# A change to a kernel

A Trainium2 kernel in Tile for eight cores. Each change is traced through the code before it is run; then its result is given, and at the end why.

## The inputs

From the reference program:

~~~python
D_MODEL = 1024
BATCH = 1
SEQ = 1024
DEPTH = 1
GRID_W = 64
CTX_LEN = 256
HEAD_DIM = 64
DIFF_HEADS = 4
DIFF_V_DIM = 2 * HEAD_DIM
GQA_HEADS = 8
GQA_KV_HEADS = 2
MIX_WIDTH = DIFF_HEADS * DIFF_V_DIM + GQA_HEADS * HEAD_DIM
IN_SIZES = (DIFF_HEADS * 2 * HEAD_DIM, DIFF_HEADS * 2 * HEAD_DIM, DIFF_HEADS * DIFF_V_DIM,
            GQA_HEADS * HEAD_DIM, GQA_KV_HEADS * HEAD_DIM, GQA_KV_HEADS * HEAD_DIM)
IN_WIDTH = sum(IN_SIZES)
ROPE_THETA = 10000.0
Q_BLOCK = 128
N_EXPERTS = 64
N_GROUPS = 8
TOPK_GROUPS = 4
TOP_K = 8
EXPERT_DIM = 256
SHARED_DIM = 256
ROUTED_SCALE = 2.5
EXPERT_BLOCK = 256
N_MOD = 6
EPS = 1e-6
kernel_name = "hybrid_diffattn_gqa_moe_dit_block"
_drawn_inputs = setup_float32
def setup_float32(seed: int = 0) -> dict:
    key = jax.random.key(0)
    ks = jax.random.split(key, 32)
    f32 = jnp.float32
    def nrm(k, shape, scale):
        return jax.random.normal(k, shape, f32) * scale
    def gain(k, shape):
        return 1.0 + 0.1 * jax.random.normal(k, shape, f32)
    L, D = DEPTH, D_MODEL
    return {
        "x": nrm(ks[0], (BATCH, SEQ, D), 1.0),
        "c": nrm(ks[1], (BATCH, D), 1.0),
        "ctx": nrm(ks[2], (BATCH, CTX_LEN, D), 1.0),
        "c_ctx": nrm(ks[3], (D,), 1.0),
        "w_mod": nrm(ks[4], (L, D, N_MOD * D), D ** -0.5),
        "b_mod": nrm(ks[5], (L, N_MOD * D), 0.02),
        "g_pre_mix": gain(ks[6], (L, D)),
        "g_post_mix": gain(ks[7], (L, D)),
        "w_in": nrm(ks[8], (L, D, IN_WIDTH), D ** -0.5),
        "q_norm_g": gain(ks[9], (L, HEAD_DIM)),
        "k_norm_g": gain(ks[10], (L, HEAD_DIM)),
        "lambda_q1": nrm(ks[11], (L, HEAD_DIM), 0.1),
        "lambda_k1": nrm(ks[12], (L, HEAD_DIM), 0.1),
        "lambda_q2": nrm(ks[13], (L, HEAD_DIM), 0.1),
        "lambda_k2": nrm(ks[14], (L, HEAD_DIM), 0.1),
        "subln_g": gain(ks[15], (L, DIFF_V_DIM)),
        "w_out": nrm(ks[16], (L, MIX_WIDTH, D), MIX_WIDTH ** -0.5),
        "g_pre_ffn": gain(ks[17], (L, D)),
        "g_post_ffn": gain(ks[18], (L, D)),
        "w_router": nrm(ks[19], (L, D, N_EXPERTS), D ** -0.5),
        "router_bias": nrm(ks[20], (L, N_EXPERTS), 0.01),
        "w_exp_gate": nrm(ks[21], (L, N_EXPERTS, D, EXPERT_DIM), D ** -0.5),
        "w_exp_up": nrm(ks[22], (L, N_EXPERTS, D, EXPERT_DIM), D ** -0.5),
        "w_exp_down": nrm(ks[23], (L, N_EXPERTS, EXPERT_DIM, D), EXPERT_DIM ** -0.5),
        "w_sh_gate": nrm(ks[24], (L, D, SHARED_DIM), D ** -0.5),
        "w_sh_up": nrm(ks[25], (L, D, SHARED_DIM), D ** -0.5),
        "w_sh_down": nrm(ks[26], (L, SHARED_DIM, D), SHARED_DIM ** -0.5),
    }
def setup_float32(seed=0):
    import zlib
    import numpy as np
    out = dict(_drawn_inputs(seed))
    spreads = {}
    factors = {}
    for name, (base, spread) in spreads.items():
        noise = np.random.default_rng([zlib.crc32(name.encode()), seed]).standard_normal(out[name].shape)
        drawn = base * np.exp(spread * noise) if base else spread * noise
        out[name] = __import__('jax').numpy.asarray(drawn.astype(out[name].dtype))
    for name, factor in factors.items():
        out[name] = (out[name] * factor).astype(out[name].dtype)
    return out
def setup_inputs():
    return {k: jnp.asarray(v).astype(jnp.bfloat16) for k, v in setup_float32(0).items()}
~~~

## The kernel

This version passes the check below. Parts that the changes do not touch are left out, as marked.

~~~python
from contextlib import ExitStack
import numpy as np
import concourse.bass as bass
from concourse import mybir
BF = mybir.dt.bfloat16
FH = mybir.dt.float16
F32 = mybir.dt.float32
I32 = mybir.dt.int32
ACT = mybir.ActivationFunctionType
ALU = mybir.AluOpType
AX = mybir.AxisListType
ET = mybir.EngineType
RG = [list(range(8))]
EPS = 1e-6
NXB = 5
NXM = 8
NXW = 3
PADROWS = 128
BOUND = 480.0
NEARLY = 3
NMID = 6
DEPTH = 3
NP = 10
def input_shard_spec():
    return {}
# ... lines 26 to 42 left out
def kernel(tc, ins, outs):
    nc = tc.nc
    out = outs[0]
    es = ExitStack()
    with es:
        _body(tc, nc, ins, out, es)
def _body(tc, nc, ins, out, es):
    PE, DVE, SC, GP, SY = nc.tensor, nc.vector, nc.scalar, nc.gpsimd, nc.sync
# ... lines 51 to 58 left out
    iop_np = np.tile(np.arange(128, dtype=np.float32)[None] + 1, (128, 1))
# ... lines 60 to 64 left out
    c32 = np.concatenate([
        tokid,
        1025.0 + p_,
        np.tile(np.arange(8, dtype=np.float32)[None] * 8, (128, 1)),
# ... lines 69 to 73 left out
    pid_d = nc.inline_tensor(np.tile(np.arange(8, dtype=np.float32)[:, None], (1, 128)), name="pidtab")
    per = es.enter_context(tc.sbuf_pool(name="per", bufs=1))
    es_a = ExitStack()
    atp = es_a.enter_context(tc.sbuf_pool(name="atp", bufs=1))
    pp = es_a.enter_context(tc.sbuf_pool(name="pp", bufs=NP))
    dr = es.enter_context(tc.tile_pool(name="dr", bufs=1, space=bass.MemoryType.DRAM))
# ... lines 80 to 91 left out
    cv = fr.tile([128, 8, 2], BF, name="cv")
    wm1 = fx.tile([128, 8, 256], BF, name="wm1")
    bm1 = fr.tile([128, 2], BF, name="bm1")
    gpre = fr.tile([128, 8], BF, name="gpre")
    c16t = fr.tile([128, 640 + 2048], FH, name="c16t")
    cbft = per.tile([128, 256], BF, name="cbft")
    c32t = per.tile([128, c32.shape[1]], F32, name="c32t")
    qkg = fr.tile([128, 2], BF, name="qkg")
    wraw = fr.tile([128, 8, 448], BF, name="wraw")
    wm2 = fr.tile([128, 8, 512], BF, name="wm2")
    bm2 = fr.tile([128, 512], BF, name="bm2")
    gvec = fr.tile([128, 3, 1024], BF, name="gvec")
    gmx = fr.tile([128, 2, 64], BF, name="gmx")
    xown = atp.tile([128, 1024], BF, name="xown")
    sublc = atp.tile([128, 1], BF, name="sublc")
    rbias = per.tile([128, 64], BF, name="rbias")
    lamv = atp.tile([128, 4, 64], BF, name="lamv")
    wout = atp.tile([128, 8, 1024], BF, name="wout")
    wrt = per.tile([128, 8, 64], BF, name="wrt")
    wshg = per.tile([128, 8, 512], BF, name="wshg")
    wshd = per.tile([128, 2, 1024], BF, name="wshd")
    ident = per.tile([128, 128], FH, name="ident")
    tri = per.tile([128, 128], FH, name="tri")
    ones = per.tile([128, 128], FH, name="ones")
    iop = per.tile([128, 128], FH, name="iop")
    SC.dma_start(out=cv[:, :, 0], in_=ins["c"].rearrange("o (p k) -> p (o k)", p=128))
    xsb = []
    xsrc = [x_t[:, 2 * i:2 * i + 2, :] for i in range(4)] + [ctx_t]
    for i in range(5):
        xsb.append(xst.tile([128, 2, 1024], BF, name="xt"))
    def ldx(i):
        SY.dma_start(out=xsb[i][:], in_=xsrc[i][:, :, :])
# ... lines 124 to 126 left out
    SY.dma_start(out=c32t[:], in_=c32_d[:, :])
    with nc.allow_non_contiguous_dma(reason="small per-partition vectors"):
        SY.dma_start(out=bm1[:], in_=bmod[:, bass.ds(pid * 256, 256)].rearrange("o (g p) -> p (o g)", p=128))
        SY.dma_start(out=gpre[:], in_=ins["g_pre_mix"].rearrange("o (k p) -> p (o k)", p=128))
# ... lines 131 to 144 left out
    hd = dr.tile([1024 + PADROWS, 1024], FH, name="hd")
    acc = dr.tile([1024 + PADROWS, 1024], BF, name="acc")
    zt = atp.tile([128, 1024], BF, name="zt")
    GP.memset(zt[:], 0.0)
    ps_es = ExitStack()
    pmm = ps_es.enter_context(tc.psum_pool(name="pmm", bufs=1))
    ssp = pmm.tile([128, 512], F32, name="m0")
# ... lines 152 to 155 left out
    def bank_of(name):
        return pools[name[0]].tile([128, 512], F32, name=name)
# ... lines 158 to 160 left out
    V = atp.tile([128, 10, 194], FH, name="V")
    GP.memset(V[:, :, 0:1], 1.0)
    GP.memset(V[:, :, 193:194], 1.0)
    sall = fr.tile([128, 5, 4], F32, name="sall")
    DVE.memset(sall[:], 0.0)
    g32 = fr.tile([128, 2], F32, name="g32")
    DVE.memset(g32[0:64, :], 1.0)
    csil = fr.tile([128, 8, 2], FH, name="csil")
    epst = per.tile([128, 4], F32, name="epst")
    DVE.memset(epst[:], EPS)
    mhalf = per.tile([128, 4], F32, name="mhalf")
    GP.memset(mhalf[:], -0.5)
    dum = fr.tile([128, 4], F32, name="dum")
# ... lines 174 to 181 left out
    m1 = fr.tile([128, 2, 2], F32, name="m1")
    m1i = DVE.tensor_tensor(out=m1[:], in0=mp[:, 0:4].rearrange("p (g v) -> p g v", g=2),
                      in1=bm1[:].unsqueeze(2).to_broadcast([128, 2, 2]), op=ALU.add)
    w0 = SY.dma_start(out=xsb[2][:], in_=xsrc[2][:, :, :])
    ldx(3)
# ... lines 187 to 199 left out
    pidf = per.tile([128, 1], F32, name="pidf")
# ... lines 201 to 222 left out
    tc.add_manual_dep(w0.ins, m1i.ins.name, mybir.DependencyInfo(mybir.DependencyClass.Sync, mybir.DependencyReason.DATA),
                      reason="the exchange goes first")
    ev1 = fr.tile([128, 8, 4], F32, name="ev1")
    with tc.collective(replica_groups=RG, shared_outs=[ev1[:]], sems=1) as cc:
        (r,) = cc.sems
        n = cc.remote_dma_broadcast_einops(ev1[:], m1[:].rearrange("p a b -> p (a b)"), remote_sem=r,
                                           repeat="R p f -> S p R f")
        cc.wait_inc(r, n, acquire=[ev1[:]])
    shv = ev1[:, 0:4, :].rearrange("p r (g v) -> p (r g) v", g=2)
    scv = ev1[:, 4:8, :].rearrange("p r (g v) -> p (r g) v", g=2)
    xnT = fr.tile([128, 8, 1280], FH, name="xnT")
    ssx = fr.tile([128, 10], F32, name="ssx")
    rsx = fr.tile([128, 10], F32, name="rsx")
    junk = fx.tile([128, 1024], BF, name="junk")
    junk2 = fx.tile([128, 1024], BF, name="junk2")
    def xsq(i, j, act):
        t = 2 * i + j
        if act:
            SC.activation(junk[:], xsb[i][:, j, :], ACT.Square, accum_out=ssx[:, t:t + 1])
        else:
            DVE.tensor_tensor_reduce(out=junk2[:], in0=xsb[i][:, j, :], in1=xsb[i][:, j, :], op0=ALU.mult, op1=ALU.add,
                                     scale=1.0, scalar=0.0, accum_out=ssx[:, t:t + 1])
    def xr(i):
        sl = slice(2 * i, 2 * i + 2)
        SC.activation(rsx[:, sl], ssx[:, sl], ACT.Sqrt, scale=1.0 / 1024, bias=epst[:, 0:1])
    def xa(i):
        xsq(i, 0, True)
        xsq(i, 1, i == 3)
        xr(i)
    def xb(i):
        xrec(i)
        xt_(xn_(i))
    def xrec(i):
        sl = slice(2 * i, 2 * i + 2)
        DVE.reciprocal(rsx[:, sl], rsx[:, sl])
    def xn_(i):
        r = []
        for j in range(2):
            t = 2 * i + j
            xn = xnp.tile([128, 1024], FH, name="xn")
            DVE.tensor_scalar(xn[:], xsb[i][:, j, :], rsx[:, t:t + 1], None, ALU.mult)
            r.append((t, xn))
        return r
    def xt_(xns):
        for t, xn in xns:
            pt = psf.tile([128, 8, 128], FH, name="pt")
            for k in range(8):
                PE.transpose(pt[:, k, :], xn[:, k * 128:(k + 1) * 128], ident[:])
            pts.append((t, pt))
    pts = []
    def xc():
        while pts:
            xc1(SC.copy if pts[0][0] % 2 else DVE.tensor_copy)
    def xc1(f):
        t, pt = pts.pop(0)
        f(xnT[:, :, t * 128:(t + 1) * 128], pt[:])
    qT = atp.tile([128, 1024], FH, name="qT")
    kT = atp.tile([128, 1280], FH, name="kT")
    Wx = fr.tile([128, 8, 448], FH, name="Wx")
    Wc = fr.tile([128, 8, 320], FH, name="Wc")
    cosg, rotg = [], []
    qkb = fr.tile([128, 4], F32, name="qkb")
    F_ = [None] * 5
    C_ = {}
    def qM(i, bank, halves=(0, 1)):
        (dst, W, c0, bias, tok0, n, which, rope, slot) = CH[i]
        if 0 in halves:
            C_[i] = dict(p=bank_of(bank))
        for h in halves:
            for k in range(4 * h, 4 * h + 4):
                PE.matmul(C_[i]["p"][:, 0:n], lhsT=W[:, k, c0:c0 + 128], rhs=xnT[:, k, tok0:tok0 + n], start=(k == 0), stop=(k == 7))
    def qf(i):
        (dst, W, c0, bias, tok0, n, which, rope, slot) = CH[i]
        f = tmp.tile([128, 512], FH, name="f")
        SC.activation(f[:, 0:n], C_[i]["p"][:, 0:n], ACT.Identity, bias=bias)
        C_[i]["f"] = f
    def sq(i):
        (dst, W, c0, bias, tok0, n, which, rope, slot) = CH[i]
        f = C_[i]["f"]
        C_[i]["sq"] = tmp.tile([128, 512], BF, name="sq")
        DVE.tensor_tensor(out=C_[i]["sq"][:, 0:n], in0=f[:, 0:n], in1=f[:, 0:n], op=ALU.mult)
    def t1(i):
        (dst, W, c0, bias, tok0, n, which, rope, slot) = CH[i]
        C_[i]["t1"] = tmp.tile([128, 512], FH, name="t1")
        GP.tensor_tensor(out=C_[i]["t1"][:, 0:n], in0=C_[i]["f"][:, 0:n], in1=cosg[which][:, tok0:tok0 + n], op=ALU.mult)
    def rp(i, bank=None):
        (dst, W, c0, bias, tok0, n, which, rope, slot) = CH[i]
        if rope:
            C_[i]["rp"] = bank_of(bank)
            PE.matmul(C_[i]["rp"][:, 0:n], lhsT=rotg[which][:], rhs=C_[i]["f"][:, 0:n], start=True, stop=True)
        for t in range(n // 128):
            PE.matmul(ssp[:, 8 * slot + 2 * t:8 * slot + 2 * t + 2], lhsT=C_[i]["sq"][:, t * 128:(t + 1) * 128], rhs=blk2,
                      start=True, stop=True)
    def sv(i):
        nt, slot = CH[i][5] // 128, CH[i][8]
        return nt, slot, ssp[:, 8 * slot:8 * slot + 2 * nt].rearrange("p (t u) -> p t u", u=2)
    def qa(i):
        nt, slot, v = sv(i)
        C_[i]["q4"] = tmp.tile([128, 4], F32, name="q4")
        SC.activation(C_[i]["q4"][:, 0:nt], v[:, :, 1], ACT.Sqrt, scale=1.0 / 64, bias=epst[:, 0:1])
    def rec(i):
        nt, slot, v = sv(i)
        C_[i]["r4"] = tmp.tile([128, 4], FH, name="r4")
        with nc.allow_low_precision("q and k are held in float16"):
            DVE.reciprocal(C_[i]["r4"][:, 0:nt], C_[i]["q4"][:, 0:nt])
        DVE.tensor_copy(sall[:, slot, 0:nt], v[:, :, 0])
    def qp(i):
        nt, slot, v = sv(i)
        q4 = tmp.tile([128, 4], F32, name="q4")
        C_[i]["r4"] = tmp.tile([128, 4], FH, name="r4")
        DVE.tensor_scalar(q4[:, 0:nt], v[:, :, 1], 1.0 / 64, EPS, ALU.mult, ALU.add)
        GP.tensor_tensor(out=C_[i]["r4"][:, 0:nt], in0=q4[:, 0:nt], in1=mhalf[:, 0:nt], op=ALU.pow)
        DVE.tensor_copy(sall[:, slot, 0:nt], v[:, :, 0])
    def t2(i):
        (dst, W, c0, bias, tok0, n, which, rope, slot) = CH[i]
        c = C_[i]
        d = dst[:, tok0:tok0 + n]
        if rope:
            t2 = tmp.tile([128, 512], FH, name="t2")
            DVE.tensor_tensor(out=t2[:, 0:n], in0=c["rp"][:, 0:n], in1=sinT[:, tok0:tok0 + n], op=ALU.mult)
            DVE.tensor_tensor(out=d, in0=c["t1"][:, 0:n], in1=t2[:, 0:n], op=ALU.add)
        else:
            DVE.tensor_scalar(d, c["f"][:, 0:n], g32[:, which:which + 1], None, ALU.mult)
    def qr(i, bank):
        F = bank_of(bank)
        for t in range(CH[i][5] // 128):
            PE.matmul(F[:, t * 128:(t + 1) * 128], lhsT=C_[i]["r4"][:, t:t + 1].to_broadcast([128, 128]), rhs=ident[:],
                      start=True, stop=True)
        C_[i]["F"] = F
    def qz(i):
        (dst, W, c0, bias, tok0, n, which, rope, slot) = CH[i]
        d = dst[:, tok0:tok0 + n]
        DVE.tensor_tensor(out=d[64:128, :], in0=d[64:128, :], in1=C_[i]["F"][64:128, 0:n], op=ALU.mult)
    def v_mm(t):
        W, off, v = (Wx, 256, 0) if t < 8 else (Wc, 128, 1)
        p = C_["v"] = bank_of("m1")
        for u in range(2):
            for k in range(8):
                PE.matmul(p[:, u * 192:(u + 1) * 192], lhsT=xnT[:, k, (t + u) * 128:(t + u + 1) * 128], rhs=W[:, k, off:off + 192],
                          start=(k == 0), stop=(k == 7))
    def v_ev(t):
        DVE.tensor_tensor(out=V[:, t:t + 2, 1:193], in0=C_["v"][:, 0:384].rearrange("p (u c) -> p u c", u=2),
                          in1=vb[:, int(t >= 8), :].unsqueeze(1).to_broadcast([128, 2, 192]), op=ALU.add)
    CH = {
# ... lines 367 to 372 left out
    def warm(n):
        w = bank_of("x0")
        for i in range(n):
            PE.matmul(w[:], lhsT=wm1[:, 0, 0:128], rhs=wm1[:, 0:2, :].rearrange("p k n -> p (k n)"), start=True, stop=True)
# ... lines 377 to 380 left out
    sc1 = fr.tile([128, 8, 2], F32, name="sc1")
    DVE.scalar_tensor_tensor(sc1[:], scv, 1.0, gpre[:].unsqueeze(2).to_broadcast([128, 8, 2]), ALU.add, ALU.mult)
    sh16 = fr.tile([128, 8, 2], FH, name="sh16")
# ... lines 384 to 410 left out
    def scale_W(eng, W, w0, r0, n, v, ks):
        for k in ks:
            if eng is GP:
                GP.tensor_scalar(W[:, k, w0:w0 + n], wraw[:, k, r0:r0 + n], sc1[:, k, v:v + 1], 0.0, ALU.mult, ALU.add)
            else:
                DVE.tensor_scalar(W[:, k, w0:w0 + n], wraw[:, k, r0:r0 + n], sc1[:, k, v:v + 1], None, ALU.mult)
    mix = atp.tile([128, 8, 128], FH, name="mix")
    mixg = atp.tile([128, 8, 64], FH, name="mixg")
    Ps, Os, at_es = {}, {}, ExitStack()
    def S(i):
        qc, kt = divmod(i, 10)
        s = pss.tile([128, 2, 512], F32, name="s")
        for u in range(2):
            PE.matmul(s[:, u, :], lhsT=kT[64 * u:64 * u + 64, kt * 128:(kt + 1) * 128],
                      rhs=qT[64 * u:64 * u + 64, qc * 512:(qc + 1) * 512], start=True, stop=True)
        Ps[i] = pp.tile([128, 2, 512], BF, name="P")
        SC.activation(Ps[i][:], s[:], ACT.Exp, scale=0.125)
    def O(i):
        qc, kt = divmod(i, 10)
        if kt == 0:
            Os[qc] = [bank_of(b)[:].rearrange("p (j c) -> p j c", j=2) for b in (("m0", "m1") if qc else ("o0", "o1"))]
        P = Ps.pop(i)
        for j in range(4):
            o = Os[qc][j // 2][:, j % 2, :]
            PE.matmul(o[:, 0:129], lhsT=P[:, 0, j * 128:(j + 1) * 128], rhs=V[:, kt, 0:129],
                      start=(kt == 0 and j % 2 == 0), stop=(kt == 9), skip_group_check=True)
            PE.matmul(o[:, 129:194], lhsT=P[:, 1, j * 128:(j + 1) * 128], rhs=V[:, kt, 129:194],
                      start=False, stop=(kt == 9), skip_group_check=True)
    def norm(qc):
        for h in range(2):
            o = Os[qc][h]
            rc = atp.tile([128, 2, 2], F32, name=f"rc{qc}{h}")
            sl = slice(4 * qc + 2 * h, 4 * qc + 2 * h + 2)
            DVE.reciprocal(rc[:, :, 0:1], o[:, :, 0:1])
            DVE.reciprocal(rc[:, :, 1:2], o[:, :, 193:194])
            DVE.tensor_tensor(out=mix[:, sl, :], in0=o[:, :, 1:129], in1=rc[:, :, 0:1].to_broadcast([128, 2, 128]), op=ALU.mult)
            DVE.tensor_tensor(out=mixg[:, sl, :], in0=o[:, :, 129:193], in1=rc[:, :, 1:2].to_broadcast([128, 2, 64]), op=ALU.mult)
# ... lines 448 to 452 left out
    for i in (1, 0):
        cg = fr.tile([128, 1024], FH, name=f"cosg{i}")
        rg = fr.tile([128, 128], FH, name=f"rotg{i}")
# ... lines 456 to 478 left out
    bvs = fr.tile([128, 4], FH, name="bvs")
# ... lines 480 to 498 left out
    vb = fr.tile([128, 2, 192], F32, name="vb")
# ... lines 500 to 516 left out
    def add_slots(pool, slots):
        for e in reversed(slots):
            wgu[e] = pool.tile([128, 8, 512], BF, name=f"wgu{e}")
            wd[e] = pool.tile([128, 2, 1024], BF, name=f"wd{e}")
    def load_expert(slot, ex):
        return [
            SY.dma_start(out=wgu[slot][:, :, 0:256], in_=weg[:, bass.ds(ex, 1)].rearrange("p e k n -> p (e k) n")),
            SY.dma_start(out=wgu[slot][:, :, 256:512], in_=weu[:, bass.ds(ex, 1)].rearrange("p e k n -> p (e k) n")),
            SY.dma_start(out=wd[slot][:], in_=wed[:, bass.ds(ex, 1)].rearrange("p e k n -> p (e k) n")),
        ]
    def after(later, earlier):
        tc.add_manual_dep(later.ins, earlier.ins.name,
                          mybir.DependencyInfo(mybir.DependencyClass.Sync, mybir.DependencyReason.DATA), reason="queue order")
    add_slots(es_l.enter_context(tc.sbuf_pool(name="late1", bufs=1, reuse_waits="tile", side="right")), range(NEARLY))
    load_expert(0, pid * 8)
    marks = per.tile([128, 4], F32, name="marks")
    def mark(c):
        return GP.memset(marks[:, c:c + 1], 0.0)
    def zero_acc(qs, first=None):
        for q in qs:
            d = SY.dma_start(out=accv[:, q, :], in_=zt[:])
            if first is not None:
                after(d, first)
# ... lines 540 to 583 left out
    m2c = fr.tile([128, 4], FH, name="m2c")
# ... lines 585 to 587 left out
    for g in range(4):
        PE.matmul(mp2[:, g * 128:(g + 1) * 128], lhsT=m2c[:, g:g + 1].to_broadcast([128, 128]), rhs=ident[:], start=True, stop=True)
    m2 = fr.tile([128, 512], FH, name="m2")
    m2i = DVE.tensor_tensor(out=m2[:], in0=mp2[:], in1=bm2[:], op=ALU.add)
    ev2 = atp.tile([128, 8, 512], FH, name="ev2")
    with tc.collective(replica_groups=RG, shared_outs=[ev2[:]], sems=1) as cc:
        (r,) = cc.sems
        n = cc.remote_dma_broadcast_einops(ev2[:], m2[:], remote_sem=r, repeat="R p f -> S p R f")
        cc.wait_inc(r, n, acquire=[ev2[:]])
    ev2v = ev2[:].rearrange("p (a b) f -> p a (b f)", a=4)
    G1 = atp.tile([128, 1024], FH, name="G1")
    S2 = atp.tile([128, 1024], FH, name="S2")
    G2 = per.tile([128, 1024], FH, name="G2")
    SH2 = ev2v[:, 1, :]
    for e in range(1, NEARLY):
        for d in load_expert(e, pid * 8 + e):
            after(d, m2i)
    SY.dma_start(out=hd[1024:, :], in_=zt[:].bitcast(FH))
    zero_acc(range(2))
    v_mm(6)
# ... lines 608 to 624 left out
    lm = atp.tile([128, 8], F32, name="lm")
    lj = atp.tile([128, 64], F32, name="lj")
    for i in range(2):
        DVE.tensor_tensor_reduce(out=lj[:], in0=lamv[:, 2 * i, :], in1=lamv[:, 2 * i + 1, :], op0=ALU.mult,
                                 op1=ALU.add, scale=1.0, scalar=0.0, accum_out=lm[:, i:i + 1])
    SC.activation(lm[:, 2:4], lm[:, 0:2], ACT.Exp)
    DVE.tensor_tensor(out=lm[:, 4:5], in0=lm[:, 2:3], in1=lm[:, 3:4], op=ALU.subtract)
    lam_init = 0.8 - 0.6
    DVE.tensor_scalar(lm[:, 5:6], lm[:, 4:5], lam_init, -1.0, ALU.add, ALU.mult)
    sub8 = atp.tile([128, 1], F32, name="sub8")
# ... lines 635 to 656 left out
    nq = fr.tile([128, 24], F32, name="nq")
    DVE.tensor_scalar(nq[:, 0:20], sall[:].rearrange("p a b -> p (a b)"), BOUND, None, ALU.is_ge)
    gm2 = fr.tile([128, 2], F32, name="gm2")
    DVE.tensor_reduce(out=gm2[:], in_=gmx[:], axis=AX.X, op=ALU.max, apply_absolute_value=True)
    DVE.tensor_tensor(out=gm2[:, 0:1], in0=gm2[:, 0:1], in1=gm2[:, 1:2], op=ALU.mult)
    DVE.tensor_scalar(nq[:, 20:21], gm2[:, 0:1], BOUND / 64.0, None, ALU.is_ge)
    bad16 = fr.tile([128, 1], FH, name="bad16")
    DVE.tensor_reduce(out=bad16[:], in_=nq[:, 0:21], axis=AX.X, op=ALU.max)
    bps = bank_of("o0")
    PE.matmul(bps[:, 0:1], lhsT=ones[:], rhs=bad16[:], start=True, stop=True)
    badi = per.tile([128, 1], I32, name="badi")
# ... lines 668 to 678 left out
    with tc.If(badv > 0):
        with ExitStack() as ea:
            pw = ea.enter_context(tc.sbuf_pool(name="slow", bufs=2, reuse_waits="tile"))
            ps1 = ea.enter_context(tc.psum_pool(name="sps", bufs=1))
            with tc.For_i(0, 8, 1) as qt:
                qs_ = pw.tile([128, 128], FH, name="qs")
                DVE.tensor_copy(qs_[:], qT[:, bass.ds(qt * 128, 128)])
                for u in range(2):
                    s = ps1.tile([128, 1280], F32, name="s")
# ... lines 688 to 690 left out
                    m = pw.tile([128, 2], F32, name="m")
                    DVE.reduce_max(m[:, 0:1], s[:], axis=AX.X)
                    DVE.tensor_scalar(m[:, 1:2], m[:, 0:1], -0.125, None, ALU.mult)
                    P = pw.tile([128, 1280], FH, name="P")
                    SC.activation(P[:], s[:], ACT.Exp, scale=0.125, bias=m[:, 1:2])
                    PT = pw.tile([128, 10, 128], FH, name="PT")
                    for h in range(2):
                        pt = ps1.tile([128, 5, 128], FH, name="pt")
# ... lines 699 to 702 left out
                    o = ps1.tile([128, 256], F32, name="o")
                    c0, w, sc, vc = (0, 128, 0, 1) if u == 0 else (129, 64, 64, 0)
                    for kt in range(10):
                        PE.matmul(o[:, 0:w + 1], lhsT=PT[:, kt, :], rhs=V[:, kt, c0:c0 + w + 1], start=(kt == 0), stop=(kt == 9))
                    DVE.reciprocal(m[:, 0:1], o[:, sc:sc + 1])
                    DVE.tensor_scalar((mixg if u else mix)[:, bass.ds(qt, 1), :].rearrange("p o f -> p (o f)"), o[:, vc:vc + w], m[:, 0:1], None, ALU.mult)
    es_mm = ExitStack()
    es_mm.enter_context(tc.manual_schedule(engines={ET.PE, ET.DVE, ET.Activation, ET.Pool, ET.SP}))
    pe_es = ExitStack()
    wk = pe_es.enter_context(tc.sbuf_pool(name="wk", bufs=1, reuse_waits="tile"))
    pb_es = ExitStack()
    psb = pb_es.enter_context(tc.psum_pool(name="psb", bufs=1))
    psa_es = ExitStack()
    ps = psa_es.enter_context(tc.psum_pool(name="ps2", bufs=1))
    st = per.tile([128, 24], F32, name="st")
    bank = psb.tile([128, 512], F32, name="tabbank")
    def warm(n):
        for _ in range(n):
            PE.matmul(bank[:], lhsT=identb, rhs=wshg[:, 0, :], start=True, stop=True)
    warm(1)
    SC.activation(st[:, 20:21], bank[:, 0:1], ACT.Sqrt, scale=0.0, bias=epst[:, 0:1])
    bank = psb.tile([128, 512], F32, name="tabbank")
    warm(5)
    mixall = atp.tile([128, 8, 128], FH, name="mixall")
    mixgall = atp.tile([128, 8, 64], FH, name="mixgall")
    with tc.collective(replica_groups=RG, shared_outs=[mixall[:], mixgall[:]], sems=1) as cc:
        (r,) = cc.sems
        n = cc.remote_dma_broadcast_einops(mixall[:], mix[:], remote_sem=r, rearrange="R p S f -> S p R f")
        n += cc.remote_dma_broadcast_einops(mixgall[:], mixg[:], remote_sem=r, rearrange="R p S f -> S p R f")
        mixed_out = mark(0)
        cc.wait_inc(r, n, acquire=[mixall[:], mixgall[:]])
    mv = mixall[:].rearrange("p (h u) f -> p h u f", u=2)
    pt = ps.tile([128, 8, 128], FH, name="ptm")
    mixT = wk.tile([128, 8, 128], FH, name="mixT")
    for k in range(4, 8):
        PE.transpose(pt[:, k, :], mixgall[:, 2 * k - 8:2 * k - 6, :].rearrange("p a b -> p (a b)"), ident[:])
    dd = wk.tile([128, 4, 128], F32, name="dd")
    for h in (0, 2):
        ddi = DVE.scalar_tensor_tensor(dd[:, h:h + 2, :], mv[:, h:h + 2, 1, :], lm[:, 5:6], mv[:, h:h + 2, 0, :], ALU.mult, ALU.add)
    queue = []
    for e in range(NEARLY, NMID):
        for d in load_expert(e, pid * 8 + e):
            after(d, mixed_out)
    sqj = wk.tile([128, 512], BF, name="sqj")
    for h in range(2):
        SC.activation(sqj[:, 0:128], dd[:, h, :], ACT.Square, accum_out=st[:, h:h + 1])
        DVE.tensor_tensor_reduce(out=sqj[:, 128:256], in0=dd[:, 2 + h, :], in1=dd[:, 2 + h, :], op0=ALU.mult, op1=ALU.add,
                                 scale=1.0, scalar=0.0, accum_out=st[:, 2 + h:3 + h])
    SC.activation(st[:, 4:8], st[:, 0:4], ACT.Sqrt, scale=1.0 / 128, bias=epst[:, 0:1])
    SC.copy(mixT[:, 4:8, :], pt[:, 4:8, :])
    DVE.reciprocal(st[:, 4:8], st[:, 4:8])
    hf = [slice(0, 512), slice(512, 1024)]
    ao = [ps.tile([128, 512], F32, name=f"ao{h}") for h in range(2)]
    warm(4)
    mixed = wk.tile([128, 4, 128], FH, name="mixed")
    ptd = ps.tile([128, 4, 128], FH, name="ptn")
    for h in range(2):
        for k in range(4, 8):
            PE.matmul(ao[h][:], lhsT=mixT[:, k, :], rhs=wout[:, k, hf[h]], start=(k == 4), stop=False)
        if h == 0:
            for g in range(4):
                DVE.tensor_scalar(mixed[:, g, :], dd[:, g, :], st[:, 4 + g:5 + g], None, ALU.mult)
                PE.transpose(ptd[:, g, :], mixed[:, g, :], ident[:])
            DVE.tensor_copy(mixT[:, 0:4, :], ptd[:])
    aG = wk.tile([128, 1024], F32, name="aG")
    x1 = per.tile([128, 1024], F32, name="x1")
    x1S = aG
    h2 = wk.tile([128, 1024], FH, name="h2")
    for h in range(2):
        for k in range(4):
            PE.matmul(ao[h][:], lhsT=mixT[:, k, :], rhs=woutd[:, k, hf[h]], start=False, stop=(k == 3))
        SC.activation(sqj[:], ao[h][:], ACT.Square, accum_out=st[:, 8 + h:9 + h])
        DVE.tensor_tensor(out=aG[:, hf[h]], in0=ao[h][:], in1=G1[:, hf[h]], op=ALU.mult)
    def rstd(c):
        DVE.tensor_tensor(out=st[:, c:c + 1], in0=st[:, c:c + 1], in1=st[:, c + 1:c + 2], op=ALU.add)
        SC.activation(st[:, c + 1:c + 2], st[:, c:c + 1], ACT.Sqrt, scale=1.0 / 1024, bias=epst[:, 0:1])
        DVE.reciprocal(st[:, c + 2:c + 3], st[:, c + 1:c + 2])
        return st[:, c + 2:c + 3]
    r1 = rstd(8)
    warm(20)
    for h in range(2):
        DVE.scalar_tensor_tensor(x1[:, hf[h]], aG[:, hf[h]], r1, xown[:, hf[h]], ALU.mult, ALU.add)
        SC.activation(sqj[:], x1[:, hf[h]], ACT.Square, accum_out=st[:, 11 + h:12 + h])
    DVE.tensor_tensor(out=x1S[:, hf[0]], in0=x1[:, hf[0]], in1=S2[:, hf[0]], op=ALU.mult)
    DVE.tensor_tensor(out=st[:, 11:12], in0=st[:, 11:12], in1=st[:, 12:13], op=ALU.add)
    SC.activation(st[:, 12:13], st[:, 11:12], ACT.Sqrt, scale=1.0 / 1024, bias=epst[:, 0:1])
    SC.activation(st[:, 21:22], epst[:, 0:1], ACT.Sigmoid)
    DVE.tensor_tensor(out=x1S[:, hf[1]], in0=x1[:, hf[1]], in1=S2[:, hf[1]], op=ALU.mult)
    r2 = st[:, 13:14]
    DVE.reciprocal(r2, st[:, 12:13])
    h2T = mixT
    pt2 = [ps.tile([128, 4, 128], FH, name=n) for n in ("ptm", "ptn")]
    for h in range(2):
        DVE.scalar_tensor_tensor(h2[:, hf[h]], x1S[:, hf[h]], r2, SH2[:, hf[h]], ALU.mult, ALU.add)
        for k in range(4):
            PE.transpose(pt2[h][:, k, :], h2[:, (4 * h + k) * 128:(4 * h + k + 1) * 128], ident[:])
    with tc.collective(replica_groups=RG, shared_outs=[hd[0:1024, :]], sems=1) as cc:
        (r,) = cc.sems
        n = cc.remote_dma_broadcast_einops(hd[0:1024, :], h2[:], remote_sem=r, repeat="R p f -> S (R p) f")
        zero_acc(range(2, 4), mark(1))
        cc.wait_inc(r, n, acquire=[hd[0:1024, :]])
    for h in range(2):
        (DVE.tensor_copy if h else SC.copy)(h2T[:, 4 * h:4 * h + 4, :], pt2[h][:])
    lg = ps.tile([128, 512], F32, name="lg")
    for k in range(8):
        PE.matmul(lg[:, 0:64], lhsT=h2T[:, k, :], rhs=wrt[:, k, :], start=(k == 0), stop=(k == 7))
    sg = wk.tile([128, 64], F32, name="sg")
    SC.activation(sg[:], lg[:, 0:64], ACT.Sigmoid)
    ss = wk.tile([128, 64], F32, name="ss")
    DVE.tensor_tensor(out=ss[:], in0=sg[:], in1=rbias[:], op=ALU.add)
    g8 = wk.tile([128, 8, 8], F32, name="g8")
    for g in range(8):
        DVE.max(g8[:, g, :], ss[:, 8 * g:8 * g + 8])
    gs = wk.tile([128, 8], F32, name="gs")
    DVE.tensor_tensor(out=gs[:], in0=g8[:, :, 0], in1=g8[:, :, 1], op=ALU.add)
    gsort = wk.tile([128, 8], F32, name="gsort")
    DVE.max(gsort[:], gs[:])
    gm = wk.tile([128, 8], F32, name="gm")
    DVE.tensor_scalar(gm[:], gs[:], gsort[:, 3:4], -1e30, ALU.is_lt, ALU.mult)
    msk = wk.tile([128, 8, 8], F32, name="msk")
    DVE.tensor_tensor(out=msk[:], in0=ss[:].rearrange("p (g e) -> p g e", g=8),
                      in1=gm[:].unsqueeze(2).to_broadcast([128, 8, 8]), op=ALU.add)
    t8 = wk.tile([128, 8], F32, name="t8")
    DVE.max(t8[:], msk[:].rearrange("p g e -> p (g e)"))
    wsel = wk.tile([128, 64], F32, name="wsel")
    DVE.scalar_tensor_tensor(wsel[:], msk[:].rearrange("p g e -> p (g e)"), t8[:, 7:8], sg[:], ALU.is_ge, ALU.mult,
                             accum_out=st[:, 14:15])
    DVE.reciprocal(st[:, 15:16], st[:, 14:15])
    wS = wk.tile([128, 64], FH, name="wS")
    DVE.tensor_scalar(wS[:], wsel[:], st[:, 15:16], 2.5, ALU.mult, ALU.mult)
    wall = per.tile([128, 8, 64], FH, name="wall")
    with tc.collective(replica_groups=RG, shared_outs=[wall[:]], sems=1) as cc:
        (r,) = cc.sems
        n = cc.remote_dma_broadcast_einops(wall[:], wS[:], remote_sem=r, repeat="R p f -> S p R f")
        routed_out = mark(2)
        zero_acc(range(4, 9), routed_out)
        cc.wait_inc(r, n, acquire=[wall[:]])
    sgu = ps.tile([128, 512], F32, name="lg")
    for k in range(8):
        PE.matmul(sgu[:], lhsT=h2T[:, k, :], rhs=wshg[:, k, :], start=(k == 0), stop=(k == 7))
    ssil = wk.tile([128, 256], F32, name="ssil")
    SC.activation(ssil[:], sgu[:, 0:256], ACT.Silu)
    sact = wk.tile([128, 256], BF, name="sact")
    DVE.tensor_tensor(out=sact[:], in0=sgu[:, 256:512], in1=ssil[:], op=ALU.mult)
    pa = ps.tile([128, 2, 128], BF, name="pa")
    for k in range(2):
        PE.transpose(pa[:, k, :], sact[:, k * 128:(k + 1) * 128], identb)
    sactT = per.tile([128, 2, 128], BF, name="sactT")
# ... lines 851 to 858 left out
    xw = mo_es.enter_context(tc.sbuf_pool(name="xw", bufs=1, reuse_waits="tile"))
    mo = mo_es.enter_context(tc.sbuf_pool(name="mo", bufs=3, reuse_waits="tile"))
    wgu += [xw.tile([128, 8, 512], BF, name=f"wgux{e}") for e in range(NXW)]
    wd += [xw.tile([128, 2, 1024], BF, name=f"wdx{e}") for e in range(NXW)]
    pm_es = ExitStack()
    pm = pm_es.enter_context(tc.psum_pool(name="pm", bufs=2))
    py = pm_es.enter_context(tc.psum_pool(name="py", bufs=2))
    NB = 8 + NXM
    pj = pm_es.enter_context(tc.psum_pool(name="pj", bufs=1))
    jkm = pj.tile([128, 512], F32, name="jkm")
    bank = psb.tile([128, 512], F32, name="tabbank")
    cpl, tbs = bank[:, 0:64], bank[:, 128:128 + 2 * NB]
    cnt = py.tile([128, 512], F32, name="y")[:, 0:64]
    tw = tabp.tile([128, 8, NB, 2], FH, name="tw")
    GP.tensor_copy(tw[:, :, :, 0], tokid_t.unsqueeze(2).to_broadcast([128, 8, NB]))
    gnum = tabp.tile([128, 8], F32, name="gnum")
    GP.tensor_scalar(gnum[:], g8_t, pidf[:], 0.0, ALU.add, ALU.add)
    ML = tabp.tile([128, 8, 8], FH, name="ML")
    wloc = wall[:, :, bass.ds(pid * 8, 8)]
    DVE.tensor_scalar(ML[:], wloc, 0.0, None, ALU.is_gt)
    ML2 = ML[:].rearrange("p j e -> p (j e)")
    MA = tabp.tile([128, 512], FH, name="MA")
    DVE.tensor_scalar(MA[:], wall[:].rearrange("p j e -> p (j e)"), 0.0, None, ALU.is_gt)
    PE.matmul(cpl, lhsT=tri[:], rhs=ML2, start=True, stop=False, skip_group_check=True)
    for d in range(1, 8):
        PE.matmul(cpl[:, 8 * d:64], lhsT=ones[:], rhs=ML2[:, 0:64 - 8 * d], start=False, stop=(d == 7), skip_group_check=True)
    for j in range(8):
        PE.matmul(cnt, lhsT=ones[:], rhs=MA[:, 64 * j:64 * j + 64], start=(j == 0), stop=(j == 7), skip_group_check=True)
    lo1 = tabp.tile([128, 8, NB], F32, name="lo1")
    DVE.scalar_tensor_tensor(lo1[:, :, 0:8], cpl.rearrange("p (j e) -> p j e", j=8), 1.0, ML[:], ALU.add, ALU.mult)
    DVE.tensor_copy(tw[:, :, 0:8, 1], wloc)
    idx = per.tile([128, NB], I32, name="idx")
    wts = per.tile([128, NB], F32, name="wts")
    tf = tabp.tile([128, NB], F32, name="tf")
    oph = {}
    def onehot(b):
        oph[b] = ohp.tile([128, 8, 128], FH, name="oph")
        DVE.tensor_tensor(out=oph[b][:], in0=iop[:].unsqueeze(1).to_broadcast([128, 8, 128]),
                          in1=lo1[:, :, b:b + 1].to_broadcast([128, 8, 128]), op=ALU.is_equal)
    def table(b):
        for j in range(8):
            PE.matmul(tbs[:, 2 * b:2 * b + 2], lhsT=oph[b][:, j, :], rhs=tw[:, j, b, :], start=(j == 0), stop=(j == 7),
                      skip_group_check=True)
    def finish(b):
        DVE.tensor_scalar(tf[:, b:b + 1], tbs[:, 2 * b:2 * b + 1], 0.0, padrow_t, ALU.is_equal, ALU.mult)
        DVE.scalar_tensor_tensor(idx[:, b:b + 1], tf[:, b:b + 1], -1.0, tbs[:, 2 * b:2 * b + 1], ALU.add, ALU.add)
        return DVE.tensor_copy(wts[:, b:b + 1], tbs[:, 2 * b + 1:2 * b + 2])
    hgs, hgT, aTs, gus = {}, {}, {}, {}
    def gather(b):
        hgs[b] = mo.tile([128, 1024], FH, name="hg")
        GP.indirect_dma_start(out=hgs[b][:], out_offset=None, in_=hd[:],
                              in_offset=bass.IndirectOffsetOnAxis(ap=idx[:, b:b + 1], axis=0))
    def sT(b):
        tp = pm.tile([128, 8, 128], FH, name="tp")
        for k in range(8):
            PE.transpose(tp[:, k, :], hgs[b][:, k * 128:(k + 1) * 128], ident[:])
        hgT[b] = mo.tile([128, 8, 128], FH, name="hgT")
        DVE.tensor_copy(hgT[b][:], tp[:])
    def sU(b, ws):
        gu = pm.tile([128, 4, 128], F32, name="gu")
        for c in range(4):
            for k in range(8):
                PE.matmul(gu[:, c, :], lhsT=wgu[ws][:, k, c * 128:(c + 1) * 128], rhs=hgT[b][:, k, :], start=(k == 0), stop=(k == 7),
                          skip_group_check=True)
        sl = mo.tile([128, 2, 128], F32, name="sl")
        SC.activation(sl[:], gu[:, 0:2, :], ACT.Silu)
        gus[b] = gu, sl
    def sM(b):
        gu, sl = gus.pop(b)
        aTs[b] = mo.tile([128, 2, 128], BF, name="aT")
        DVE.tensor_tensor(out=aTs[b][:], in0=gu[:, 2:4, :], in1=sl[:], op=ALU.mult)
    def sY(b, ws, both=False):
        ys = mo.tile([128, 1024], BF, name="ys")
        y = [py.tile([128, 512], F32, name="y") for _ in range(2)]
# ... lines 933 to 942 left out
    def slot(b):
        return b if b < 8 + NXW else b - 8 - NXW
    xs = tabp.tile([128, 6, 64], F32, name="xs")
    nbi = tabp.tile([128, 64], I32, name="nbi")
    xv = tabp.tile([128, 4, NXM], F32, name="xv")
    gidi = tabp.tile([128, NXM], I32, name="gidi")
    ovi = tabp.tile([128, 1], I32, name="ovi")
    def ranges():
        DVE.tensor_scalar(nbi[:], cnt, 127.0, None, ALU.add)
        DVE.tensor_scalar(nbi[:], nbi[:], 7, None, ALU.logical_shift_right)
        DVE.tensor_scalar(xs[:, 0, :], nbi[:], -1.0, 0.0, ALU.add, ALU.max)
        DVE.tensor_tensor_scan(xs[:, 1, :], one_t, xs[:, 0, :], 0.0, ALU.mult, ALU.add)
    def numbers(m0, n):
        m = slice(m0, m0 + n)
        DVE.tensor_tensor(out=le[:, 0:n, :], in0=xs[:, 1:2, :].to_broadcast([128, n, 64]),
                          in1=gnum[:, m].unsqueeze(2).to_broadcast([128, n, 64]), op=ALU.is_le)
        DVE.tensor_reduce(out=xv[:, 0, m], in_=le[:, 0:n, :], axis=AX.X, op=ALU.add)
        DVE.tensor_scalar(gidi[:, m], xv[:, 0, m], 63.0, None, ALU.min)
    def levels(m0, n):
        m = slice(m0, m0 + n)
        DVE.tensor_tensor(out=le[:, 0:n, :], in0=le[:, 0:n, :], in1=xs[:, 0:1, :].to_broadcast([128, n, 64]), op=ALU.mult)
        DVE.tensor_reduce(out=xv[:, 1, m], in_=le[:, 0:n, :], axis=AX.X, op=ALU.add)
        DVE.scalar_tensor_tensor(xv[:, 2, m], gnum[:, m], 1.0, xv[:, 1, m], ALU.add, ALU.subtract)
        DVE.tensor_scalar(xv[:, 3, m], xv[:, 0, m], 63.5, 1000.0, ALU.is_ge, ALU.mult)
        DVE.tensor_tensor(out=xv[:, 2, m], in0=xv[:, 2, m], in1=xv[:, 3, m], op=ALU.add)
        DVE.tensor_scalar(xv[:, 2, m], xv[:, 2, m], 128.0, None, ALU.mult)
    R1 = tabp.tile([128, 512], F32, name="R1")
    R1v = R1[:].rearrange("p (j e) -> p j e", j=8)
    le = tabp.tile([128, NXM, 64], F32, name="le")
    why = "the value is a clamped expert number"
    def expert_registers(m0, n):
        return nc.values_load_multi_w_load_instructions(gidi[0:1, m0:m0 + n], engines=(ET.SP, ET.Pool), min_val=0, max_val=63,
                                                        skip_runtime_bounds_check_because=why)[1]
    def columns(m, g):
        GP.tensor_scalar(lo1[:, :, 8 + m], R1v[:, :, bass.ds(g, 1)].rearrange("p j o -> p (j o)"), xv[:, 2, m:m + 1], 0.0,
                         ALU.subtract, ALU.add)
        GP.tensor_copy(tw[:, :, 8 + m, 1], wall[:, :, bass.ds(g, 1)].rearrange("p j o -> p (j o)"))
    def warmy(n):
        for _ in range(n):
            PE.matmul(jkm[:], lhsT=tri[:], rhs=MA[:], start=True, stop=True)
    def load_pieces(w, e):
        for c in range(2):
            for k in range(2):
                src = (weg, weu)[c][:, e, 4 * k:4 * k + 4].rearrange("p e k n -> p (e k) n")
                queue.append(SY.dma_start(out=wgu[w][:, 4 * k:4 * k + 4, 256 * c:256 * c + 256], in_=src))
        for k in range(2):
            queue.append(SY.dma_start(out=wd[w][:, k:k + 1, :], in_=wed[:, e, k:k + 1].rearrange("p e k n -> p (e k) n")))
        for i in range(len(queue) - 6, len(queue)):
            after(queue[i], queue[i - DEPTH])
    def load_extra(m):
        load_pieces(slot(8 + m), bass.ds(gids[m], 1))
    NBS = 8 + NXB
    onehot(0)
    table(0)
    cpa = py.tile([128, 512], F32, name="y")
    PE.matmul(cpa[:], lhsT=tri[:], rhs=MA[:], start=True, stop=False, skip_group_check=True)
    for d in range(1, 8):
        PE.matmul(cpa[:, 64 * d:512], lhsT=ones[:], rhs=MA[:, 0:512 - 64 * d], start=False, stop=(d == 7), skip_group_check=True)
    finish(0)
    gather(0)
    onehot(1)
    table(1)
    ranges()
    fin1 = finish(1)
    gather(1)
    queue += [routed_out] * DEPTH
# ... lines 1009 to 1018 left out
    for b in range(NBS):
        sU(b, slot(b))
        if b == 0:
            table(2)
            finish(2)
            gather(2)
        elif b + 3 < NBS:
# ... lines 1026 to 1032 left out
        if b + 3 < NBS:
            finish(b + 3)
            gather(b + 3)
        if 0 <= b - 3 < NXB:
# ... lines 1037 to 1047 left out
        if b == 6:
            DVE.tensor_scalar(ovi[:], xs[:, 1, 63:64], 8.0 * NXB + 0.5, None, ALU.is_ge)
        if b == 9:
            ovv = nc.values_load(ovi[0:1, 0:1], min_val=0, max_val=1, skip_runtime_bounds_check_because="a comparison gives 0 or 1")
# ... lines 1052 to 1076 left out
    hf = [slice(0, 512), slice(512, 1024)]
    ya = [fin.tile([128, 8, 512], BF, name=f"ya{h}") for h in range(2)]
    yo = [pf.tile([128, 512], F32, name=f"yo{h}") for h in range(2)]
    jk = pf.tile([128, 512], F32, name="jk")
    with tc.collective(replica_groups=RG, shared_outs=[ya[0][:], ya[1][:]], sems=2) as cc:
# ... lines 1082 to 1087 left out
        for i in range(36):
            PE.matmul(jk[:], lhsT=identb, rhs=wshd[:, 0, 0:512], start=True, stop=True)
            if i == 0:
                SC.activation(st[:, 20:21], jk[:, 0:1], ACT.Sqrt, scale=0.0, bias=epst[:, 0:1])
                jk = pf.tile([128, 512], F32, name="jk2")
        for h in range(2):
            cc.wait_inc(cc.sems[h], n, acquire=[ya[h][:]])
    sqf = fin.tile([128, 512], BF, name="sqf")
    ot = fin.tile([128, 1024], F32, name="ot")
    ob = fin.tile([128, 1024], BF, name="obf")
    oall = fin.tile([128, 8, 1024], BF, name="oall")
# ... lines 1099 to 1102 left out
        DVE.tensor_tensor(out=ot[:, hf[h]], in0=yo[h][:], in1=G2[:, hf[h]], op=ALU.mult)
    DVE.tensor_tensor(out=st[:, 16:17], in0=st[:, 16:17], in1=st[:, 17:18], op=ALU.add)
# ... lines 1105 to 1109 left out
    with tc.collective(replica_groups=RG, shared_outs=[oall[:]], sems=2) as cc:
        for h in range(2):
            n = cc.remote_dma_broadcast_einops(oall[:, :, hf[h]], ob[:, hf[h]], remote_sem=cc.sems[h], repeat="R p f -> S p R f")
        for h in range(2):
            cc.wait_inc(cc.sems[h], n, acquire=[oall[:, :, hf[h]]])
    for h in range(2):
        (SY if h else SC).dma_start(out=ov[:, :, hf[h]], in_=oall[:, :, hf[h]])
~~~

## The check

Each version is built for the chip and then run in the instruction-level simulator with its race detector on. The run must end, and the outputs must be finite and agree with the reference within bounds. A version can fail by a data race, a semaphore race, a deadlock, NaN or inf, wrong values, a read of memory that it has not written, or a refusal by the build. The simulator fills memory that was never written with NaN and refuses most reads of bytes that still belong to an earlier tile. Tile gives a tile its slot at its first write; tiles of one tag take their slots in the order in which the code first writes them, while other ready work may be reordered; a deadlock over slots is found when the kernel is built.

## Change 1, to the kernel above

~~~diff
--- before.py
+++ after.py
@@ -144,7 +144,7 @@
     wed = ins["w_exp_down"].rearrange("o e (k p) n -> p (o e) k n", p=128)
     hd = dr.tile([1024 + PADROWS, 1024], FH, name="hd")
     acc = dr.tile([1024 + PADROWS, 1024], BF, name="acc")
-    zt = atp.tile([128, 1024], BF, name="zt")
+    zt = per.tile([128, 1024], BF, name="zt")
     GP.memset(zt[:], 0.0)
     ps_es = ExitStack()
     pmm = ps_es.enter_context(tc.psum_pool(name="pmm", bufs=1))
@@ -593,6 +593,7 @@
     with tc.collective(replica_groups=RG, shared_outs=[ev2[:]], sems=1) as cc:
         (r,) = cc.sems
         n = cc.remote_dma_broadcast_einops(ev2[:], m2[:], remote_sem=r, repeat="R p f -> S p R f")
+        mod_out = mark(3)
         cc.wait_inc(r, n, acquire=[ev2[:]])
     ev2v = ev2[:].rearrange("p (a b) f -> p a (b f)", a=4)
     G1 = atp.tile([128, 1024], FH, name="G1")
@@ -601,9 +602,8 @@
     SH2 = ev2v[:, 1, :]
     for e in range(1, NEARLY):
         for d in load_expert(e, pid * 8 + e):
-            after(d, m2i)
+            after(d, mod_out)
     SY.dma_start(out=hd[1024:, :], in_=zt[:].bitcast(FH))
-    zero_acc(range(2))
     v_mm(6)
     S(8)
     v_ev(6)
@@ -743,6 +743,7 @@
     for e in range(NEARLY, NMID):
         for d in load_expert(e, pid * 8 + e):
             after(d, mixed_out)
+    zero_acc(range(3), mixed_out)
     sqj = wk.tile([128, 512], BF, name="sqj")
     for h in range(2):
         SC.activation(sqj[:, 0:128], dd[:, h, :], ACT.Square, accum_out=st[:, h:h + 1])
@@ -796,47 +797,45 @@
         DVE.scalar_tensor_tensor(h2[:, hf[h]], x1S[:, hf[h]], r2, SH2[:, hf[h]], ALU.mult, ALU.add)
         for k in range(4):
             PE.transpose(pt2[h][:, k, :], h2[:, (4 * h + k) * 128:(4 * h + k + 1) * 128], ident[:])
-    with tc.collective(replica_groups=RG, shared_outs=[hd[0:1024, :]], sems=1) as cc:
-        (r,) = cc.sems
-        n = cc.remote_dma_broadcast_einops(hd[0:1024, :], h2[:], remote_sem=r, repeat="R p f -> S (R p) f")
-        zero_acc(range(2, 4), mark(1))
-        cc.wait_inc(r, n, acquire=[hd[0:1024, :]])
-    for h in range(2):
-        (DVE.tensor_copy if h else SC.copy)(h2T[:, 4 * h:4 * h + 4, :], pt2[h][:])
-    lg = ps.tile([128, 512], F32, name="lg")
-    for k in range(8):
-        PE.matmul(lg[:, 0:64], lhsT=h2T[:, k, :], rhs=wrt[:, k, :], start=(k == 0), stop=(k == 7))
-    sg = wk.tile([128, 64], F32, name="sg")
-    SC.activation(sg[:], lg[:, 0:64], ACT.Sigmoid)
-    ss = wk.tile([128, 64], F32, name="ss")
-    DVE.tensor_tensor(out=ss[:], in0=sg[:], in1=rbias[:], op=ALU.add)
-    g8 = wk.tile([128, 8, 8], F32, name="g8")
-    for g in range(8):
-        DVE.max(g8[:, g, :], ss[:, 8 * g:8 * g + 8])
-    gs = wk.tile([128, 8], F32, name="gs")
-    DVE.tensor_tensor(out=gs[:], in0=g8[:, :, 0], in1=g8[:, :, 1], op=ALU.add)
-    gsort = wk.tile([128, 8], F32, name="gsort")
-    DVE.max(gsort[:], gs[:])
-    gm = wk.tile([128, 8], F32, name="gm")
-    DVE.tensor_scalar(gm[:], gs[:], gsort[:, 3:4], -1e30, ALU.is_lt, ALU.mult)
-    msk = wk.tile([128, 8, 8], F32, name="msk")
-    DVE.tensor_tensor(out=msk[:], in0=ss[:].rearrange("p (g e) -> p g e", g=8),
-                      in1=gm[:].unsqueeze(2).to_broadcast([128, 8, 8]), op=ALU.add)
-    t8 = wk.tile([128, 8], F32, name="t8")
-    DVE.max(t8[:], msk[:].rearrange("p g e -> p (g e)"))
-    wsel = wk.tile([128, 64], F32, name="wsel")
-    DVE.scalar_tensor_tensor(wsel[:], msk[:].rearrange("p g e -> p (g e)"), t8[:, 7:8], sg[:], ALU.is_ge, ALU.mult,
-                             accum_out=st[:, 14:15])
-    DVE.reciprocal(st[:, 15:16], st[:, 14:15])
-    wS = wk.tile([128, 64], FH, name="wS")
-    DVE.tensor_scalar(wS[:], wsel[:], st[:, 15:16], 2.5, ALU.mult, ALU.mult)
+    def send_h2(cc, h):
+        return cc.remote_dma_broadcast_einops(hd[0:1024, hf[h]], h2[:, hf[h]], remote_sem=cc.sems[h], repeat="R p f -> S (R p) f")
     wall = per.tile([128, 8, 64], FH, name="wall")
-    with tc.collective(replica_groups=RG, shared_outs=[wall[:]], sems=1) as cc:
-        (r,) = cc.sems
-        n = cc.remote_dma_broadcast_einops(wall[:], wS[:], remote_sem=r, repeat="R p f -> S p R f")
-        routed_out = mark(2)
-        zero_acc(range(4, 9), routed_out)
-        cc.wait_inc(r, n, acquire=[wall[:]])
+    with tc.collective(replica_groups=RG, shared_outs=[hd[0:1024, hf[0]], hd[0:1024, hf[1]], wall[:]], sems=3) as cc:
+        n = send_h2(cc, 0)
+        for h in range(2):
+            (DVE.tensor_copy if h else SC.copy)(h2T[:, 4 * h:4 * h + 4, :], pt2[h][:])
+        lg = ps.tile([128, 512], F32, name="lg")
+        for k in range(8):
+            PE.matmul(lg[:, 0:64], lhsT=h2T[:, k, :], rhs=wrt[:, k, :], start=(k == 0), stop=(k == 7))
+        sg = wk.tile([128, 64], F32, name="sg")
+        SC.activation(sg[:], lg[:, 0:64], ACT.Sigmoid)
+        ss = wk.tile([128, 64], F32, name="ss")
+        DVE.tensor_tensor(out=ss[:], in0=sg[:], in1=rbias[:], op=ALU.add)
+        g8 = wk.tile([128, 8, 8], F32, name="g8")
+        for g in range(8):
+            DVE.max(g8[:, g, :], ss[:, 8 * g:8 * g + 8])
+        gs = wk.tile([128, 8], F32, name="gs")
+        DVE.tensor_tensor(out=gs[:], in0=g8[:, :, 0], in1=g8[:, :, 1], op=ALU.add)
+        gsort = wk.tile([128, 8], F32, name="gsort")
+        DVE.max(gsort[:], gs[:])
+        gm = wk.tile([128, 8], F32, name="gm")
+        DVE.tensor_scalar(gm[:], gs[:], gsort[:, 3:4], -1e30, ALU.is_lt, ALU.mult)
+        msk = wk.tile([128, 8, 8], F32, name="msk")
+        DVE.tensor_tensor(out=msk[:], in0=ss[:].rearrange("p (g e) -> p g e", g=8),
+                          in1=gm[:].unsqueeze(2).to_broadcast([128, 8, 8]), op=ALU.add)
+        t8 = wk.tile([128, 8], F32, name="t8")
+        DVE.max(t8[:], msk[:].rearrange("p g e -> p (g e)"))
+        wsel = wk.tile([128, 64], F32, name="wsel")
+        DVE.scalar_tensor_tensor(wsel[:], msk[:].rearrange("p g e -> p (g e)"), t8[:, 7:8], sg[:], ALU.is_ge, ALU.mult,
+                                 accum_out=st[:, 14:15])
+        DVE.reciprocal(st[:, 15:16], st[:, 14:15])
+        wS = wk.tile([128, 64], FH, name="wS")
+        DVE.tensor_scalar(wS[:], wsel[:], st[:, 15:16], 2.5, ALU.mult, ALU.mult)
+        nw = cc.remote_dma_broadcast_einops(wall[:], wS[:], remote_sem=cc.sems[2], repeat="R p f -> S p R f")
+        send_h2(cc, 1)
+        cc.wait_inc(cc.sems[2], nw, acquire=[wall[:]])
+        for h in range(2):
+            cc.wait_inc(cc.sems[h], n, acquire=[hd[0:1024, hf[h]]])
     sgu = ps.tile([128, 512], F32, name="lg")
     for k in range(8):
         PE.matmul(sgu[:], lhsT=h2T[:, k, :], rhs=wshg[:, k, :], start=(k == 0), stop=(k == 7))
@@ -1003,9 +1002,11 @@
     onehot(1)
     table(1)
     ranges()
-    fin1 = finish(1)
+    finish(1)
     gather(1)
-    queue += [routed_out] * DEPTH
+    gathered = mark(2)
+    zero_acc(range(3, 9), gathered)
+    queue += [gathered] * DEPTH
     for e in range(NMID, 8):
         load_pieces(e, bass.ds(pid * 8 + e, 1))
     numbers(0, NXB)
~~~

### Trace

1. The hunks in order.
 - `zt` (BF, 2048 B per partition) moves from `atp` to `per`.
 - `mod_out = mark(3)` enters the ev2 collective; it writes `marks[:, 3:4]`.
 - Loads of experts 1 and 2 hang on `mod_out` instead of `m2i`; `zero_acc(range(2))` goes.
 - `zero_acc(range(3), mixed_out)` follows the loads of experts 3 to 5.
 - The hd and wall collectives become one, with `sems=3`: hd column halves on sems 0 and 1, `wall` on sem 2, the router inside. `mark(1)`, `routed_out` and two `zero_acc` calls go.
 - `fin1` becomes a plain call; `gathered = mark(2)`, `zero_acc(range(3, 9), gathered)` and `queue += [gathered] * DEPTH` follow `gather(1)`.

2. `zt`: are its bytes alive at the last reader? The last `zero_acc` now runs after `xw`, `mo` and `tabp` are opened. The place where `es_a` closes is left out (before line 851, or in 851 to 858). `per` is entered on `es`, which lives to the end, so the bytes stay owned either way. `GP.memset(zt[:], 0.0)` is still the writer and precedes every reader. The `bitcast(FH)` use gives [128, 1024] of zeros as before.

3. Space. While `atp` and `per` are both live the move is neutral. In the expert phase `per` is 2 KiB larger. Printed large parts: 11 expert slots of 8192 + 4096 B are 132 KiB; `mo` is 3 × (2048 + 2048 + 1024 + 512 + 2048) = 22.5 KiB; `per` is roughly 25 KiB; `tabp` is roughly 8 KiB. That is near 188 KiB, against about 208 KiB usable as the Trainium skill has it in its SBUF page. `ohp`'s buffer count and `c32`'s width are left out, so the total cannot be formed. Growth is small and nothing printed reaches the limit.

4. `mark(3)`: is the column in range? `marks` is [128, 4], so column 3 is its last. It is a GP memset into SBUF, legal, and has no data dependence. If no manual schedule is active here (the lines before are left out in part), Tile may run the memset early; the loads of experts 1 and 2 may then start sooner. They write `wgu[1]`, `wgu[2]` and their `wd`, tiles with their own tracked dependences. Nothing needs `m2i` to precede them, and the memset waits on no SP work that stands behind these loads, so no cycle arises.

5. Does every row chunk of `acc` still get zeros? Before: 0–1, 2–3, 4–8. After: 0–2, then 3–8. `acc` has 1024 + 128 = 1152 rows, nine chunks of 128, so all nine are written once. The scatter into `acc` is in left-out lines after `sY`; in the printed order `sY` is only called after `ranges()` and the new `zero_acc`, in or after lines 1009 to 1018. Those accesses share the `acc` tile, so the accumulate depends on the zero DMAs through Tile's write tracking. The skill warns that an accumulate beside a plain write of the same bytes loses data unless the semaphore is waited for; that tracked dependence provides the wait.

6. Can the new SP order hang? SP under the manual schedule: loads 3–5, zeros 0–2, then zeros 3–8 behind `gathered`, then `load_pieces(6)`, `load_pieces(7)`. `gathered` is a Pool memset after `gather(1)`. `gather(1)` needs `idx[:, 1:2]` from `finish(1)`, which needs `table(1)`, `wall` and `lo1`; none of these needs the SP items behind `gathered`. The expert-number loads into SP and Pool registers come later, after `numbers`. Pool therefore always reaches the mark.

7. The `queue` arithmetic. Length is 3 at the start. `load_pieces(6)` appends 6, so i runs 3 to 8: 3, 4, 5 wait on `gathered` at 0, 1, 2, and 6, 7, 8 on 3, 4, 5. For e = 7, i runs 9 to 14 and waits on 6 to 11. No index reaches before the list, and no item waits on a later one.

8. The merged collective: operands. `hf` is defined before `ao`, so `send_h2` sees it. The source `h2[:, hf[h]]` is [128, 512] FH; rank R's rows land in `hd[R*128:(R+1)*128, hf[h]]`. Last-dimension runs are 1024 B, contiguous, above the 512 B read-modify-write threshold. The halves are disjoint in bytes, although their row-interleaved address extents overlap. Would a coarse range tracker object? The printed `oall[:, :, hf[h]]` sends have the same interleaved shape, but list the whole tile in `shared_outs`. Listing two interleaved halves is new; whether the builder compares extents is not settled by a printed line, but the bytes themselves do not conflict.

9. Semaphores. `n` comes from half 0 and is used for both halves; both sends have equal shape, so equal counts. `nw` belongs to sem 2 alone. Each semaphore has a single send per rank and one full-count wait, so no increment of another stream can satisfy a wait. The send order 0, 2, 1 differs from the wait order 2, 0, 1, but every core issues all three sends before any wait, so cores do not wait in a ring.

10. Compute inside the block: is it legal? The final ya collective already holds PE matmuls and an SC activation. The router chain reads `h2T`, `wrt`, `rbias` and `pt2`, all written before or inside, in the old order. `wS` is written by the `tensor_scalar` directly above its send. `wall` is now allocated ahead of the block, in `per`, with only the collective as writer; its first reads (`ML`, `MA`) follow the wait on sem 2.

11. Waits that left with the old blocks. The old hd wait preceded the router, which reads no `hd`. The reader, `gather(0)`, takes `in_=hd[:]`, so it overlaps both acquired halves and the pad rows from `hd[1024:, :] `; it comes after both waits. `mark(1)` only gated the zero DMAs.

12. The late second half keeps `h2` in use longer. `h2` is in `wk`, whose space may be reused with `reuse_waits="tile"`. `wS`, also in `wk`, is sent at the same late point in the passing version, and the send reads its tile as a tracked access; release waits for it likewise. Nothing printed rewrites `h2` afterwards.

13. Dropped names: `fin1` and `routed_out` have no other printed use; lines 1009 to 1018 and other gaps are left out, so a use there cannot be examined. `m2i` remains defined.

14. Weighing: no certain fault appears. The riskiest new access is the late send of `h2[:, hf[1]]` into `hd`, read by the gathers; `cc.wait_inc(cc.sems[h], n, acquire=[hd[0:1024, hf[h]]])` for both halves closes it. The residual risks are the interleaved shared outputs, the 2 KiB of space, and hidden uses of a dropped name. The forecast is a pass.

Verdict before the run: it passes the check (chance of passing: 77 in 100).

### Result

The version passed the check.

## Why change 1 passed

A near version deadlocked:

~~~text
concourse.bass_interp.DeadlockException: Deadlock detected!
Core 0, ins I-1535, BassTilePoolBoundary (release boundary of pool atp) from kernel.py::854 deadlocked waiting for instruction I-1653, InstDMACopy from kernel.py::537 to complete in instruction I-1535
Core 0, ins I-1535, BassTilePoolBoundary (release boundary of pool atp) from kernel.py::854 deadlocked waiting for instruction I-1654, InstDMACopy from kernel.py::537 to complete in instruction I-1535
Core 0, ins I-1535, BassTilePoolBoundary (release boundary of pool atp) from kernel.py::854 deadlocked waiting for instruction I-3124, BassTileRelease from test.py::544 to start in instruction I-1535
[cut]
~~~

From that version to this one:

~~~diff
--- before.py
+++ after.py
@@ -145,5 +145,5 @@
     hd = dr.tile([1024 + PADROWS, 1024], FH, name="hd")
     acc = dr.tile([1024 + PADROWS, 1024], BF, name="acc")
-    zt = atp.tile([128, 1024], BF, name="zt")
+    zt = per.tile([128, 1024], BF, name="zt")
     GP.memset(zt[:], 0.0)
     ps_es = ExitStack()
~~~

The riskiest place is the source of the late zero stores. `zero_acc(range(3, 9), gathered)` reads `zt` after the expert-phase pools are opened, and `gathered = mark(2)` follows `gather(1)`. What keeps this right is `zt = per.tile([128, 1024], BF, name="zt")`: `per` is entered on `es`, which closes at the end of the kernel.

The near version differs only in taking `zt` from `atp`. Its message names I-1535, "release boundary of pool atp", waiting for I-1653 and I-1654, copies made in `zero_acc`, and for the start of a release, I-3124 (likely that of `zt`). Both copies have higher ids than the boundary. The closing of `atp` is not printed; likely later work that leads to `gathered` stood behind the boundary, while the copies stood behind `gathered`.

The message shows a pool's release boundary waiting for copies that were issued after it and read a tile of that pool; such a reader closes a cycle when it also waits on work that stands behind the boundary. In the kernel before the change `zt` was safe in `atp` because its last printed reader, `zero_acc(range(4, 9), routed_out)`, stood in the routing block, before the expert pools.

The `hd` halves hold too: gathers read `hd[:]` and therefore wait for the counts of both acquired halves.

On a chip. No chip run of this version is shown, and a pass in the simulator leaves that open.

The trace in hindsight. The forecast was right. Step 2 decided it: it asked whether the bytes of `zt` outlive the last reader and closed that with `per` on `es`. It did not say that the alternative is a hang at the pool's boundary, and step 6 looked for cycles only through data and queue order, not through a pool's boundary. Step 14 ranked the late `h2` send above it. The concern in step 9 about the order of sends and waits was idle: by default `cc.wait_inc` executes nothing, and later accesses of the acquired buffers wait for the count.

The recounts hold: nine chunks of 128 rows, `queue` indices 3 to 8 and 9 to 14, 132 KiB of expert slots, 22.5 KiB of `mo`. Steps 2, 3, 5 and 13 touched left-out lines; whether a manual schedule is active in step 4 also rests on left-out lines, and its earlier start is a guess. The pass settles, for build and simulator, the interleaved `shared_outs`, the added 2 KiB and the dropped names.

To carry over. When a change moves reads of a tile past the point where its pool closes, and makes them wait on work issued after that point, check that the tile's pool outlives those reads; otherwise the release boundary and the reads can wait on each other.
